# A change to a kernel

A Trainium2 kernel in Tile. Each change is traced through the code before it is run; then its result is given, and at the end why.

## The inputs

From the reference program:

~~~python
D_MODEL = 1024
BATCH = 1
SEQ = 512
DEPTH = 1
CONV_WIDTH = D_MODEL
CONV_SIZE = 31
SSM_WIDTH = D_MODEL // 2
SSM_GROUP = 16
SSM_GROUPS = SSM_WIDTH // SSM_GROUP
SSM_STATE = 64
DT_MIN = 0.001
DT_MAX = 0.1
RMS_EPS = 1e-6
LN_EPS = 1e-5
IN_SPLITS = (2 * CONV_WIDTH, CONV_WIDTH, SSM_WIDTH, SSM_WIDTH, D_MODEL, D_MODEL)
IN_WIDTH = sum(IN_SPLITS)
IN_OFFSETS = [int(v) for v in np.cumsum(IN_SPLITS)[:-1]]
DEPTH_2 = 2
N_EVEN = (DEPTH_2 + 1) // 2
N_ODD = DEPTH_2 // 2
NORM_EPS = 1e-6
D_FF = 2816
CONV_WIDTH_2 = D_MODEL // 2
CONV_GROUPS = 8
CONV_TAPS = 3
RWKV_WIDTH = D_MODEL - CONV_WIDTH_2
RWKV_HEAD = 64
RWKV_HEADS = RWKV_WIDTH // RWKV_HEAD
DECAY_RANK = 32
ICLR_RANK = 32
GATE_RANK = 96
RWKV_GN_EPS = 64e-5
RWKV_SHIFT_COLS = 3 * RWKV_WIDTH + DECAY_RANK + ICLR_RANK + GATE_RANK
EVEN_IN = 3 * CONV_WIDTH_2 + RWKV_SHIFT_COLS
MLA_HEADS = 8
Q_RANK = 384
KV_RANK = 256
NOPE_DIM = 128
ROPE_DIM = 64
V_DIM = 128
QK_DIM = NOPE_DIM + ROPE_DIM
ROPE_THETA = 10000.0
def setup_inputs(seed=0):
    out = dict(first_inputs(seed))
    for name, value in second_inputs(seed + 1).items():
        if name != "x":
            out[name + "_2"] = value
    return out
def setup_inputs(seed=0):
    import zlib
    import numpy as np
    out = dict(_drawn_inputs(seed))
    spreads = {}
    factors = {'conv_ln_bias': 3.199,
     'ssm_lambda_re': 8.0,
     'ssm_b_re': 2.859,
     'ssm_b_im': 2.893,
     'ssm_c_re': 2.885,
     'ssm_c_im': 2.822,
     'b_ssm_glu': 8.0,
     'rwkv_w_up_2': 4.399,
     'rwkv_a0_2': 5.451,
     'rwkv_k_k_2': 5.859,
     'rwkv_k_a_2': 8.0,
     'rwkv_ln_w_2': 8.0,
     'rwkv_ln_b_2': 8.0,
     'mla_q_a_norm_2': 8.0,
     'mla_kv_a_norm_2': 8.0,
     'mla_q_norm_2': 8.0,
     'mla_k_norm_2': 8.0}
    for name, (base, spread) in spreads.items():
        noise = np.random.default_rng([zlib.crc32(name.encode()), seed]).standard_normal(out[name].shape)
        drawn = base * np.exp(spread * noise) if base else spread * noise
        out[name] = __import__('jax').numpy.asarray(drawn.astype(out[name].dtype))
    for name, factor in factors.items():
        out[name] = (out[name] * factor).astype(out[name].dtype)
    return out
~~~

## The kernel

This version passes the check below. Parts that the changes do not touch are left out, as marked.

~~~python
import math
from contextlib import ExitStack
import numpy as np
import concourse.bass as bass
from concourse import mybir
F32 = mybir.dt.float32
R = mybir.dt.float32r
AF = mybir.ActivationFunctionType
ALU = mybir.AluOpType
PSUM = bass.MemoryType.PSUM
T = 512
D = 1024
TWO_PI = 2.0 * math.pi
# ... lines 14 to 18 left out
VEC = {}
_o = 0
for _n, _w in (
    ("pre_g", 8), ("conv_b", 8), ("ln_g", 8), ("ln_b", 8), ("post_g", 8), ("b_glu", 4),
    ("ng", 48), ("conv_w", 248), ("mu", 14), ("w0", 4), ("a0", 4), ("k_k", 4), ("k_a", 4), ("r_k", 4),
    ("gn_w", 4), ("gn_b", 4), ("cw3", 12), ("qan", 3), ("kvan", 2), ("qn", 2), ("kn", 2), ("invf", 1),
):
    VEC[_n] = (_o, _o + _w)
    _o += _w
NVEC = _o
def tiles_kxm(w, cols):
    k = w.shape[0] // 128
    return w.reshape(k, 128, w.shape[1])[:, :, cols].transpose(1, 0, 2)
def pack(inp):
    f = {}
    a = {k: np.asarray(v) for k, v in inp.items()}
    f["xT"] = a["x"][0].T.reshape(8, 128, T).transpose(1, 0, 2)
    def pairs(w, tiles):
        k = w.shape[0] // 128
# ... lines 38 to 44 stand in the diff
    wso = pairs(a["w_ssm_out"][0], [(i,) for i in range(8)])
    f["w_cs"] = np.concatenate([wco, wso], 2)
    f["w_glu"] = pairs(a["w_ssm_glu"][0], [(0, 1, 2, 3)])
    f["w_out"] = pairs(a["w_out"][0], [(2 * i, 2 * i + 1) for i in range(4)])
    def chan(v):
        return v.reshape(-1, 128).T
    vec = np.empty((128, NVEC), np.float32)
    def put(n, v):
        s, e = VEC[n]
        vec[:, s:e] = v
    put("pre_g", chan(a["pre_norm_gain"][0]))
# ... lines 56 to 59 left out
    put("b_glu", chan(a["b_ssm_glu"][0]))
    put("ng", chan(a["norm_gains_2"]))
    put("conv_w", a["conv_w"][0].T.reshape(8, 128, 31).transpose(1, 0, 2).reshape(128, 248))
# ... lines 63 to 66 left out
    put("mu", mu.T)
    for n, src in (("w0", "rwkv_w0_2"), ("a0", "rwkv_a0_2"), ("k_k", "rwkv_k_k_2"), ("k_a", "rwkv_k_a_2"),
                   ("r_k", "rwkv_r_k_2"), ("gn_w", "rwkv_ln_w_2"), ("gn_b", "rwkv_ln_b_2")):
        put(n, chan(a[src][0]))
# ... lines 71 to 73 left out
    for n, src in (("qn", "mla_q_norm_2"), ("kn", "mla_k_norm_2")):
        w = a[src][0]
# ... lines 76 to 78 left out
    f["vec"] = vec
# ... lines 80 to 104 left out
    f["even_out"] = np.stack([outw(slice(0, 4), slice(0, 4)), outw(slice(0, 4), slice(4, 8)),
                              outw(slice(4, 6), slice(0, 8)), outw(slice(6, 8), slice(0, 8))])
    lr, li = a["ssm_lambda_re"][0].T, a["ssm_lambda_im"][0].T
    ld = np.repeat(a["ssm_log_dt"][0][None], 128, 0)
    f["s5p"] = np.concatenate([np.concatenate([lr, lr], 0), np.concatenate([li, li], 0), ld], 1)
    br, bi = (a[n][0].transpose(1, 0, 2).reshape(64, 512) for n in ("ssm_b_re", "ssm_b_im"))
    cr, ci = (a[n][0].transpose(2, 0, 1).reshape(64, 512) for n in ("ssm_c_re", "ssm_c_im"))
    f["s5bc"] = np.concatenate([np.concatenate(p, 0) for p in ((br, bi), (bi, br), (cr, ci), (ci, cr))], 1)
    f["s5d"] = a["ssm_d"][0].T
# ... lines 114 to 118 left out
    return {k: np.ascontiguousarray(v) for k, v in f.items()}
class Prog:
    def __init__(self, ctx, tc, ap):
        self.tc, self.nc, self.ap = tc, tc.nc, ap
        nc = self.nc
# ... lines 124 to 133 stand in the diff
        nc.vector.memset(self.ones, 1.0)
        self.ident = self.const.tile([128, 128], F32, name="ident")
        nc.gpsimd.affine_select(out=self.ident, in_=self.ones, pattern=[[1, 128]], base=0,
                                channel_multiplier=-1, compare_op=ALU.is_equal, fill=0.0)
        self.eps6 = self.const.tile([128, 1], F32, name="eps6")
# ... lines 139 to 141 left out
        self.x = [self.res.tile([128, T], F32, name=f"x{k}") for k in range(8)]
        self.xh = [self.res.tile([128, T], R, name=f"xh{k}") for k in range(8)]
        self.xl = [self.res.tile([128, T], R, name=f"xl{k}") for k in range(8)]
        self.rs = None
        self.ph = None
    def v(self, name, i):
        s = VEC[name][0] + i
        return self.vec[:, s:s + 1]
    def t(self, name, tag="t", shape=(128, T), dt=F32):
# ... lines 151 to 156 stand in the diff
        for o in range(0, n, 1024):
            m = min(1024, n - o)
            raw = self.wr.tile([128, 1024], F32, name="raw", tag="raw")
            h = self.whp.tile([128, 1024], R, name="wh", tag="wh")
            l = self.wlp.tile([128, 1024], R, name="wl", tag="wl")
            nc.sync.dma_start(raw[:, :m], src[:, o:o + m])
            nc.scalar.copy(h[:, :m], raw[:, :m])
            nc.vector.tensor_tensor(out=l[:, :m], in0=raw[:, :m], in1=h[:, :m].bitcast(F32), op=ALU.subtract)
            hs.append(h)
            ls.append(l)
        return hs, ls
    def mm3(self, ps, h, l, off, xh, xl, start=True, stop=True):
        n = len(xh)
        for k in range(n):
            i, o = divmod(off + 128 * k, 1024)
            s = slice(o, o + 128)
            a, b = start and k == 0, stop and k == n - 1
            self.nc.tensor.matmul(ps, h[i][:, s], xh[k], start=a, stop=False)
            self.nc.tensor.matmul(ps, h[i][:, s], xl[k], start=False, stop=False)
            self.nc.tensor.matmul(ps, l[i][:, s], xh[k], start=False, stop=b)
    def split(self, src, hi, lo):
        self.nc.scalar.copy(hi, src)
        self.nc.vector.tensor_tensor(out=lo, in0=src, in1=hi.bitcast(F32), op=ALU.subtract)
    def sumsq(self, src, acc, out=None):
        nc = self.nc
        if acc is None:
            acc = self.t("acc", "acc")
            nc.scalar.activation(acc, src, AF.Square)
        else:
            sq = self.t("sq", "sq")
            nc.scalar.activation(sq, src, AF.Square)
            nc.gpsimd.tensor_tensor(out=acc, in0=acc, in1=sq, op=ALU.add)
        return acc
    def prep(self, k, g, acc):
        nc = self.nc
        nc.scalar.activation(self.xh[k], self.x[k], AF.Copy, scale=g)
        nc.vector.scalar_tensor_tensor(out=self.xl[k], in0=self.x[k], scalar=g, in1=self.xh[k].bitcast(F32),
                                       op0=ALU.mult, op1=ALU.subtract)
# ... lines 195 to 201 stand in the diff
        r = (self.t("rsl", local if local == "rs" else "t") if local else self.res.tile([128, T], F32, name="rs", tag="rs"))
        nc.vector.reciprocal(r, s)
        return r
def gcol(P, L, j, k):
    return P.v("ng", (L * 3 + j) * 8 + k)
def ffn(P, L, j, nxt, out=None):
    nc, tc = P.nc, P.tc
    gu, dn = P.ap["ffn_gu"][L * 2 + j], P.ap["ffn_dn"][L * 2 + j]
    rs = P.rs
    with tc.tile_pool(name=f"f{L}{j}", bufs=2) as ph, tc.tile_pool(name=f"m{L}{j}", bufs=1) as mp:
        P.ph = ph
        mh = [mp.tile([128, T], R, name=f"mh{i}") for i in range(11)]
        ml = [mp.tile([128, T], R, name=f"ml{i}") for i in range(11)]
        acc = None
        for hh in range(2):
            for f in range(11):
                h, l = P.wload(gu[hh * 11 + f], 2048)
                pg = P.ps()
                P.mm3(pg, h, l, 0, P.xh, P.xl)
                pu = P.ps()
                P.mm3(pu, h, l, 1024, P.xh, P.xl)
                gp = P.t("gp", "gp")
                nc.vector.tensor_tensor(out=gp, in0=pg, in1=rs, op=ALU.mult)
                sg = P.t("sg", "sg")
                nc.scalar.activation(sg, gp, AF.Silu)
                up = P.t("up", "up")
                nc.vector.tensor_tensor(out=up, in0=pu, in1=rs, op=ALU.mult)
# ... lines 229 to 231 left out
            for o in range(8):
                h, l = P.wload(dn[hh, o], 1408)
                ps = P.ps()
                P.mm3(ps, h, l, 0, mh, ml)
                nc.vector.scalar_tensor_tensor(out=P.x[o], in0=ps, scalar=0.5, in1=P.x[o],
                                               op0=ALU.mult, op1=ALU.add)
                if hh == 1:
                    if nxt is not None:
                        acc = P.prep(o, gcol(P, *nxt, o), acc)
                    else:
                        nc.sync.dma_start(out[:, o, :], P.x[o])
        if nxt is not None:
            P.rs = P.rstd_of(acc)
def s5_tables(P, mp):
    nc = P.nc
    V = nc.vector
    GP = nc.gpsimd
    sm = P.s5
    n_ = [0]
    def small(m=1):
        n_[0] += 1
        return sm.tile([128, m, 32] if m > 1 else [128, 32], F32, name=f"s5t{n_[0]}")
    def tmp(m=1):
        return sm.tile([128, m, 32] if m > 1 else [128, 32], F32, name="s5x", tag=f"s5x{m}", bufs=12 if m == 1 else 4)
    def tt(out, a, b, op, e=V):
# ... lines 257 to 264 stand in the diff
    V.memset(sgn[0:64], 1.0)
    V.memset(sgn[64:128], -1.0)
    nsgn = sm.tile([128, 1], F32, name="nsgn")
    V.memset(nsgn[0:64], -1.0)
    V.memset(nsgn[64:128], 1.0)
    halfpi = sm.tile([128, 1], F32, name="halfpi")
    V.memset(halfpi, math.pi / 2)
    lr, li, ld = prm[:, 0:32], prm[:, 32:64], prm[:, 64:96]
    dt, lrdt, mag, th = small(), small(), small(), small()
    nc.scalar.activation(dt, ld, AF.Exp)
    tt(lrdt, lr, dt, ALU.mult)
    nc.scalar.activation(mag, lrdt, AF.Exp)
    tt(th, li, dt, ALU.mult)
    n1, r = small(), small()
    V.tensor_scalar(out=n1, in0=th, scalar1=1.0 / TWO_PI, scalar2=MAGIC, op0=ALU.mult, op1=ALU.add)
    V.tensor_scalar(out=n1, in0=n1, scalar1=MAGIC, scalar2=None, op0=ALU.subtract)
    V.scalar_tensor_tensor(out=r, in0=n1, scalar=-PI_C1, in1=th, op0=ALU.mult, op1=ALU.add)
    V.scalar_tensor_tensor(out=r, in0=n1, scalar=-PI_C2, in1=r, op0=ALU.mult, op1=ALU.add)
    V.scalar_tensor_tensor(out=r, in0=n1, scalar=-PI_C3, in1=r, op0=ALU.mult, op1=ALU.add)
    V.tensor_scalar(out=r, in0=r, scalar1=PI_CLAMP, scalar2=-PI_CLAMP, op0=ALU.min, op1=ALU.max)
    ab = small()
    V.scalar_tensor_tensor(out=ab, in0=r, scalar=-1.0, in1=r, op0=ALU.mult, op1=ALU.max)
# ... lines 287 to 293 stand in the diff
    tt(pi[:, 1], mag, sn, ALU.mult)
    ar, ai = pr[:, 1], pi[:, 1]
    am1, den, t1, t2, zr, zi = (small() for _ in range(6))
    V.tensor_scalar(out=am1, in0=ar, scalar1=1.0, scalar2=None, op0=ALU.subtract)
    tt(den, lr, lr, ALU.mult)
    tt(t1, li, li, ALU.mult)
    tt(den, den, t1, ALU.add)
    V.reciprocal(den, den)
    tt(t1, am1, lr, ALU.mult)
    tt(t2, ai, li, ALU.mult)
    tt(t1, t1, t2, ALU.add)
    tt(zr, t1, den, ALU.mult)
    tt(t1, ai, lr, ALU.mult)
    tt(t2, am1, li, ALU.mult)
    tt(t1, t1, t2, ALU.subtract)
    tt(zi, t1, den, ALU.mult)
    V.tensor_scalar(out=zi, in0=zi, scalar1=nsgn, scalar2=None, op0=ALU.mult)
    bb, bbs = (sm.tile([128, 32, 16], F32, name=n) for n in ("s5bb", "s5bbs"))
# ... lines 312 to 323 stand in the diff
        tt(u1, a_r, b_r, ALU.mult)
        tt(u2, a_i, b_i, ALU.mult)
        tt(o_r, u1, u2, ALU.subtract)
        u3, u4 = tmp(m), tmp(m)
        tt(u3, a_r, b_i, ALU.mult)
        tt(u4, a_i, b_r, ALU.mult)
        tt(o_i, u3, u4, ALU.add)
    cmul(pr[:, 2], pi[:, 2], ar, ai, ar, ai, 1)
    p2 = [pr[:, 2], pi[:, 2]]
    cmul(pr[:, 3], pi[:, 3], ar, ai, *p2, 1)
    cmul(pr[:, 4], pi[:, 4], *p2, *p2, 1)
# ... lines 335 to 341 stand in the diff
    mg8 = small()
    tt(mg8, mag, mag, ALU.mult)
    tt(mg8, mg8, mg8, ALU.mult)
    tt(mg8, mg8, mg8, ALU.mult)
    ssn = small()
    V.tensor_scalar(out=ssn, in0=sn, scalar1=sgn, scalar2=None, op0=ALU.mult)
    rot = []
    c, s = cs, ssn
    for i in range(8):
        w, u1, u2 = tmp(), tmp(), tmp()
        c2, s2 = (small(), small()) if i >= 2 else (tmp(), tmp())
        tt(u1, c, c, ALU.mult)
        tt(u2, s, s, ALU.mult)
        tt(c2, u1, u2, ALU.subtract)
        V.scalar_tensor_tensor(out=s2, in0=c, scalar=2.0, in1=s, op0=ALU.mult, op1=ALU.mult)
        tt(u1, c2, c2, ALU.mult)
        tt(u2, s2, s2, ALU.mult)
        tt(w, u1, u2, ALU.add)
        V.tensor_scalar(out=w, in0=w, scalar1=-0.5, scalar2=1.5, op0=ALU.mult, op1=ALU.add)
        tt(c2, c2, w, ALU.mult)
        tt(s2, s2, w, ALU.mult)
        c, s = c2, s2
        if i >= 2:
            rot.append((c, s))
    prr, nspr = small(8), small(8)
    for j in range(8):
        V.tensor_copy(prr[:, j], pr[:, 7 - j])
        V.tensor_copy(nspr[:, j], nspi[:, 7 - j])
    perm = sm.tile([128, 128], F32, name="perm")
    V.tensor_copy(perm[:, 0:64], P.ident[:, 64:128])
    V.tensor_copy(perm[:, 64:128], P.ident[:, 0:64])
    return dict(bc=bc, bb=bb, bbs=bbs, dd=dd, prr=prr, nspr=nspr, spr=spr, npi=npi, mg8=mg8, rot=rot, perm=perm)
def s5_quarter(P, tb, q, u_dram, y_dram):
    nc = P.nc
    V, GP = nc.vector, nc.gpsimd
# ... lines 377 to 397 stand in the diff
    GP.memset(s[:, :, 0:1], 0.0)
    ra = P.t("ra").rearrange("p (g k) -> p g k", g=8)
    for i in range(6):
        m = 1 << i
        cq, sq = (a[:, gs].unsqueeze(2).to_broadcast([128, 8, m]) for a in tb["rot"][i])
        A, B, C, S_ = ra[:, :, 0:m], ra[:, :, m:2 * m], c[:, :, m:2 * m], s[:, :, m:2 * m]
        GP.tensor_tensor(out=A, in0=c[:, :, 0:m], in1=cq, op=ALU.mult)
        GP.tensor_tensor(out=B, in0=s[:, :, 0:m], in1=sq, op=ALU.mult)
        GP.tensor_tensor(out=C, in0=A, in1=B, op=ALU.subtract)
        GP.tensor_tensor(out=A, in0=s[:, :, 0:m], in1=cq, op=ALU.mult)
        GP.tensor_tensor(out=B, in0=c[:, :, 0:m], in1=sq, op=ALU.mult)
# ... lines 409 to 433 stand in the diff
    u = P.t("us").rearrange("p (g k) -> p g k", g=8)
    ud = u_dram[128 * q:128 * q + 128, :].rearrange("(g h) (j k) -> j h g k", h=16, j=8)
    for j in range(8):
# ... lines 437 to 448 stand in the diff
    V.tensor_tensor(out=vs, in0=vs, in1=flat(c), op=ALU.mult)
# ... lines 450 to 456 stand in the diff
    st3, p23, vr3 = (a.rearrange("p (g k) -> p g k", g=8) for a in (st, p2, vr))
# ... lines 458 to 464 stand in the diff
        nc.tensor.matmul(o, w2[:, g, 1:9, :].rearrange("p j h -> p (j h)"), sh[:, g, :], start=False, stop=True)
    yq = P.t("yq").rearrange("p (g k) -> p g k", g=8)
    nc.scalar.copy(flat(yq), py)
    yd = y_dram[128 * q:128 * q + 128, :].rearrange("(g h) (j k) -> j h g k", h=16, j=8)
    for j in range(8):
        nc.sync.dma_start(yd[j], yq[16 * j:16 * j + 16])
GELU_C = math.sqrt(2.0 / math.pi)
def jk(ap):
    return ap.rearrange("p (j k) -> p k j", j=8)
def kj(ap):
    return ap.rearrange("p (k j) -> p k j", j=8)
def block1(P, nxt):
    nc, tc, ap = P.nc, P.tc, P.ap
    V, GP, A = nc.vector, nc.gpsimd, nc.scalar
    TT = V.tensor_tensor
# ... lines 480 to 504 stand in the diff
            for a in range(2):
                ps = P.ps()
# ... lines 507 to 532 stand in the diff
                cu = cup.tile([128, 30 + T], F32, name="cu")
                GP.memset(cu[:, 0:30], 0.0)
                STT(out=cu[:, 30:], in0=vb, scalar=1.0, in1=ca, op0=ALU.add, op1=ALU.mult)
                y = yc[k]
                if k in CONV_POOL:
                    A.activation(y, cu[:, 0:T], AF.Identity, scale=hcw[:, 31 * k:31 * k + 1], bias=P.v("conv_b", k))
                    for j in range(1, 31):
                        w = P.t("cw", "cw")
                        A.activation(w, cu[:, j:j + T], AF.Copy, scale=hcw[:, 31 * k + j:31 * k + j + 1])
                        GP.tensor_tensor(out=y, in0=y, in1=w, op=ALU.add)
                else:
                    V.tensor_scalar(out=y, in0=cu[:, 0:T], scalar1=hcw[:, 31 * k:31 * k + 1],
                                    scalar2=P.v("conv_b", k), op0=ALU.mult, op1=ALU.add)
# ... lines 546 to 569 stand in the diff
            nc.sync.dma_start(y, y_dram[128 * q:128 * q + 128, :])
            A.activation(p, y, AF.Square)
            V.tensor_scalar(out=p, in0=p, scalar1=0.044715, scalar2=1.0, op0=ALU.mult, op1=ALU.add)
            TT(out=p, in0=p, in1=y, op=ALU.mult)
            A.activation(p, p, AF.Tanh, scale=GELU_C)
            STT(out=g, in0=p, scalar=1.0, in1=y, op0=ALU.add, op1=ALU.mult)
            gh, gl = c(f"ygh{q}", R), c(f"ygl{q}", R)
            P.split(g, gh, gl)
            yg.append(g), ygh.append(gh), ygl.append(gl)
# ... lines 579 to 585 stand in the diff
            STT(out=t, in0=t, scalar=1.0, in1=yg[e], op0=ALU.add, op1=ALU.mult)
            TT(out=t, in0=t, in1=zs[e], op=ALU.mult)
# ... lines 588 to 596 stand in the diff
        for k in range(8):
            TT(out=yc[k], in0=yc[k], in1=mean, op=ALU.subtract)
            acc = P.sumsq(yc[k], acc)
        rl = P.rstd_of(acc, D, P.eps5, local=True)
        ch, cl = [], []
        for k in range(8):
# ... lines 603 to 624 stand in the diff
            pco = P.ps()
            P.mm3(pco, h, l, 0, ch, cl)
# ... lines 627 to 633 stand in the diff
        for i in range(4):
            h, l = P.wload(ap["w_out"][i], 2048)
            for a in range(2):
                ps = P.ps()
                P.mm3(ps, h, l, 1024 * a, P.xh, P.xl)
                o = c("og")
                A.activation(o, ps, AF.Copy, scale=P.v("post_g", 2 * i + a))
                acc = P.sumsq(ps, acc)
                og.append(o)
                nc.sync.dma_start(P.x[2 * i + a], ap["xT"][:, 2 * i + a, :])
        rp = P.rstd_of(acc, local=True)
        acc = None
        for k in range(8):
            TT(out=og[k], in0=og[k], in1=rp, op=ALU.mult)
# ... lines 648 to 654 stand in the diff
    nc, tc, ap = P.nc, P.tc, P.ap
    V, GP, A = nc.vector, nc.gpsimd, nc.scalar
    TT, STT, TS = V.tensor_tensor, V.scalar_tensor_tensor, V.tensor_scalar
    MM = nc.tensor.matmul
    rs = P.rs
    with ExitStack() as ctx:
        E = ctx.enter_context
        ph0 = E(tc.tile_pool(name="ev", bufs=1))
        tp = E(tc.tile_pool(name="evt", bufs=29))
        kp = E(tc.tile_pool(name="evk", bufs=7))
        dp = E(tc.tile_pool(name="evd", bufs=2, space=bass.MemoryType.DRAM))
        pools = {"t": tp}
        class PH:
            @staticmethod
            def tile(shape, dt, name, tag):
                return pools.get(tag, ph0).tile(shape, dt, name=name, tag=tag)
        P.ph = PH
        def c(name, shape, dt=F32):
            return ph0.tile(list(shape), dt, name=name)
        def t(name, dt=F32):
            return P.t(name, dt=dt)
        def k4(name):
            return kp.tile([128, 1024], F32, name=name, tag="k4")
        half = c("half", (128, 16))
        for i, n in enumerate(("w0", "a0", "k_a")):
            TS(out=half[:, 4 * i:4 * i + 4], in0=P.vec[:, VEC[n][0]:VEC[n][1]], scalar1=0.5, scalar2=None, op0=ALU.mult)
# ... lines 681 to 697 left out
        GP.affine_select(out=selT, in_=selT, pattern=[[-2, 2], [-1, 2], [0, 64]], base=0, channel_multiplier=1,
                         compare_op=ALU.is_equal, fill=0.0)
        mask = c("mask", (128, 128))
        V.memset(mask, 1.0)
        for h in range(2):
            GP.affine_select(out=mask[64 * h:64 * h + 64, 0:64], in_=mask[64 * h:64 * h + 64, 0:64], pattern=[[1, 64]],
                             base=0, channel_multiplier=-1, compare_op=ALU.is_gt, fill=0.0)
            GP.affine_select(out=mask[64 * h:64 * h + 64, 64:128], in_=mask[64 * h:64 * h + 64, 64:128],
                             pattern=[[1, 64]], base=0, channel_multiplier=-1, compare_op=ALU.is_ge, fill=0.0)
        rst = c("rst", (128, T))
# ... lines 708 to 715 left out
        def proj(i):
            h, l = P.wload(ap["even_in"][i], 2048)
            out = []
            for a in range(2):
                ps = P.ps()
                P.mm3(ps, h, l, 1024 * a, P.xh, P.xl)
                out.append(ps)
            return out
        ptn = [0]
        def shifted(ps, mi, out):
            pt = ph0.tile([128, 1 + T], F32, name="pt", tag="pt", bufs=2)
            GP.memset(pt[:, 0:1], 0.0)
            TT(out=pt[:, 1:], in0=ps, in1=rs, op=ALU.mult)
            GP.tensor_tensor(out=out, in0=pt[:, 0:T], in1=pt[:, 1:], op=ALU.subtract)
            STT(out=out, in0=out, scalar=P.v("mu", mi), in1=pt[:, 1:], op0=ALU.mult, op1=ALU.add)
            return out
        xd = dp.tile([128, 8, T], F32, name="xd", bufs=1)
# ... lines 733 to 735 left out
        pa, pb = proj(0)
        shifted(pa, 12, la)
        A.activation(la[0:32], la[0:32], AF.Tanh)
        shifted(pb, 13, lg)
        A.activation(lg, lg, AF.Tanh, scale=0.5)
# ... lines 741 to 743 left out
        gt, bv, yo = {}, {}, {}
        def prep_half(hf):
            k_, r_, v_, kkr = {}, {}, {}, {}
            for jj, ps in enumerate(proj(1 + 3 * hf)):
                j = 2 * hf + jj
                k_[j] = shifted(ps, 4 + j, t("k"))
            pss = P.ps("kk")
            for jj in range(2):
                j = 2 * hf + jj
                kkr[j] = t("kkr")
                TS(out=kkr[j], in0=k_[j], scalar1=P.v("k_k", j), scalar2=None, op0=ALU.mult)
                sq = t("sq")
                A.activation(sq, kkr[j], AF.Square)
                MM(pss[0:32], sel[:, jj, :], sq, start=jj == 0, stop=jj == 1)
            nr = t("nr")[0:32]
            TS(out=nr, in0=pss[0:32], scalar1=1e-24, scalar2=None, op0=ALU.max)
            A.activation(nr, nr, AF.Sqrt)
            V.reciprocal(nr, nr)
            for jj, ps in enumerate(proj(2 + 3 * hf)):
                j = 2 * hf + jj
                r_[j] = shifted(ps, j, t("r"))
            for jj, ps in enumerate(proj(3 + 3 * hf)):
                j = 2 * hf + jj
                v_[j] = shifted(ps, 8 + j, t("v"))
            ar, bk, pc = {}, {}, {}
            for jj in range(2):
                j = 2 * hf + jj
                js = slice(128 * j, 128 * j + 128)
# ... lines 772 to 774 left out
                A.activation(ld, ps, AF.Tanh, scale=0.5, bias=hw0(j))
                TS(out=ld, in0=ld, scalar1=1.0, scalar2=DECAY_C, op0=ALU.add, op1=ALU.mult)
                V.tensor_tensor_scan(out=L, data0=rst, data1=ld, initial=0.0, op0=ALU.mult, op1=ALU.add)
                GP.tensor_tensor(out=ld, in0=L, in1=ld, op=ALU.subtract)
# ... lines 779 to 781 left out
                A.activation(e3, L, AF.Exp, scale=-1.0)
# ... lines 783 to 787 left out
                A.activation(ta, ps, AF.Tanh, scale=0.5, bias=ha0(j))
# ... lines 789 to 842 left out
            for tt_ in range(1, 32):
                nq = tt_ // 2 + 1
                tmp = ph0.tile([128, 512], F32, name="tmp", tag="tmp", bufs=1)
# ... lines 846 to 852 left out
            for jj in range(2):
# ... lines 854 to 858 left out
                x1 = t("x1")[64:96]
# ... lines 860 to 876 left out
            for jj in range(2):
                j = 2 * hf + jj
                b3 = bk[j].rearrange("p (c a) -> p c a", c=8)
                GP.tensor_tensor(out=b3, in0=b3, in1=pc[j].unsqueeze(2).to_broadcast([128, 8, 128]), op=ALU.mult)
                for g in range(2):
# ... lines 882 to 889 left out
                    u_ = t("uv")
# ... lines 891 to 893 left out
        def chain_half(hf, d):
            for jj in range(2):
                yo[2 * hf + jj] = P.x[4 + jj]
            for cc in range(8):
                g, c4 = cc // 4, cc % 4
                cs = slice(128 * c4, 128 * c4 + 128)
                for jj in range(2):
# ... lines 901 to 907 left out
                    u_, b_, w = d["uv"][j, g], d["bkh"][j, g], d["wt"][j]
# ... lines 909 to 933 left out
        def post_half(hf):
            pv = P.ps("var")
            for jj in range(2):
# ... lines 937 to 940 left out
                sq = t("sq")
# ... lines 942 to 957 left out
        def outp(i, ks, os, done):
            h, l = P.wload(ap["even_out"][i], 2048)
            acc = None
            for n, o in enumerate(os):
# ... lines 962 to 964 left out
                if done:
                    acc = P.prep(o, gcol(P, *nxt, o), acc)
# ... lines 967 to 1002 left out
        acc = outp(3, range(6, 8), range(8), True)
        P.rs = P.rstd_of(acc)
# ... lines 1005 to 1007 left out
def odd(P, nxt):
    nc, tc, ap = P.nc, P.tc, P.ap
    V, GP, A = nc.vector, nc.gpsimd, nc.scalar
    TT, STT, TS = V.tensor_tensor, V.scalar_tensor_tensor, V.tensor_scalar
    MM = nc.tensor.matmul
    rs = P.rs
    with ExitStack() as ctx:
        E = ctx.enter_context
        ph0 = E(tc.tile_pool(name="od", bufs=1))
        tp = E(tc.tile_pool(name="odt", bufs=42))
        ptp = E(tc.tile_pool(name="odp", bufs=1))
        dp = E(tc.tile_pool(name="odd", bufs=1, space=bass.MemoryType.DRAM))
        pools = {"t": tp}
        class PH:
            @staticmethod
            def tile(shape, dt, name, tag):
                return pools.get(tag, ph0).tile(shape, dt, name=name, tag=tag)
        P.ph = PH
        def c(name, shape, dt=F32):
            return ph0.tile(list(shape), dt, name=name)
        def t(name, dt=F32):
            return P.t(name, dt=dt)
# ... lines 1030 to 1035 left out
        ang, n1 = t("ang"), t("n1")
# ... lines 1037 to 1046 left out
        A.activation(ct, n1, AF.Sin, scale=-1.0, bias=hp_)
# ... lines 1048 to 1060 left out
        GP.affine_select(out=neg, in_=neg, pattern=[[-1, 128]], base=0, channel_multiplier=1,
                         compare_op=ALU.is_ge, fill=-1e30)
# ... lines 1063 to 1070 left out
        GP.affine_select(out=sTr, in_=sTr, pattern=[[-2, 4], [-1, 2], [0, 64]], base=0, channel_multiplier=1,
                         compare_op=ALU.is_equal, fill=0.0)
# ... lines 1073 to 1078 left out
        zr = t("zr")
# ... lines 1080 to 1082 left out
        def proj(i):
            h, l = P.wload(ap["odd_in"][i], 2048)
            out = []
            for a in range(2):
                ps = P.ps()
                P.mm3(ps, h, l, 1024 * a, P.xh, P.xl)
                out.append(ps)
            return out
        def normed(pss, g, n):
            cs, acc = [], None
            for ps in pss:
                w = t("cw")
                TT(out=w, in0=ps, in1=rs, op=ALU.mult)
                acc = P.sumsq(w, acc)
# ... lines 1097 to 1115 left out
        TT(out=kg, in0=pe, in1=rs, op=ALU.mult)
# ... lines 1117 to 1123 left out
        def kall():
            pn = P.ps("kst")
            MM(pn[0:32], selp, kpsq[0:64], start=True, stop=False)
            for hf in range(2):
                h, l = P.wload(ap["k_up"][hf], 1024)
                for ii in range(4):
# ... lines 1130 to 1132 left out
                    sq = t("sq")
# ... lines 1134 to 1138 left out
        def kpair(p):
            kh, kl = [], []
            for i in range(3):
                pb = P.ps("kb")
# ... lines 1143 to 1145 left out
                src = kgs[2 * p + i] if i < 2 else t("kro")
# ... lines 1147 to 1151 left out
        def qpair(p):
# ... lines 1153 to 1155 left out
            for i in range(3):
                ps = P.ps()
                P.mm3(ps, h, l, 384 * i, cqh, cql)
                sq = t("sq")
# ... lines 1160 to 1191 left out
        def small(name):
            return ph0.tile([128, 1], F32, name=name, tag=name, bufs=4)
        ofs, oh, ol = [], [], []
        def head(h, K, Q):
# ... lines 1196 to 1199 left out
            pa, pb_ = pth[0], ptl[0]
            for b in range(4):
# ... lines 1202 to 1212 left out
                mx, nb, sm = small("mx"), small("nb"), small("sm")
# ... lines 1214 to 1228 left out
            for k in range(4):
                q0_ = min(128 * k, 256)
                qs = slice(q0_, T)
                va, vb = vh[2 * k + h // 4][:, hs], vl[2 * k + h // 4][:, hs]
# ... lines 1233 to 1248 left out
        for of in ofs:
# ... lines 1250 to 1252 left out
        acc = None
        for o in range(8):
            nc.sync.dma_start(P.x[o], xd[:, o, :])
        for o in range(8):
# ... lines 1257 to 1260 left out
            acc = P.prep(o, gcol(P, *nxt, o), acc)
        P.rs = P.rstd_of(acc)
# ... lines 1263 to 1268 left out
        P = Prog(ctx, tc, ap)
# ... lines 1270 to 1276 left out
def kernel(**inputs):
# ... lines 1278 to 1283 left out
    for name in _ORDER:
        a = packed[name]
        arrays[f"in_{name}_dram"] = a
        args.append(nc.dram_tensor(f"in_{name}_dram", a.shape, mybir.dt.from_np(a.dtype), kind="ExternalInput").ap())
    args.append(nc.dram_tensor("out_0_dram", (128, 8, T), F32, kind="ExternalOutput").ap())
# ... lines 1289 to 1293 left out
~~~

## The check

Each version is built for the chip and then run in the instruction-level simulator with its race detector on. The run must end, and the outputs must be finite and agree with the reference within bounds. A version can fail by a data race, a semaphore race, a deadlock, NaN or inf, wrong values, a read of memory that it has not written, or a refusal by the build. The simulator fills memory that was never written with NaN and refuses most reads of bytes that still belong to an earlier tile. Tile gives a tile its slot at its first write; tiles of one tag take their slots in the order in which the code first writes them, while other ready work may be reordered; a deadlock over slots is found when the kernel is built.

## Change 1, to the kernel above

~~~diff
--- before.py
+++ after.py
@@ -38,7 +38,7 @@
         w4 = w.reshape(k, 128, w.shape[1] // 128, 128).transpose(2, 1, 0, 3)
         return np.stack([np.stack([w4[i] for i in p], 1) for p in tiles]).reshape(len(tiles), 128, -1)
     win = a["w_in"][0]
-    order = [(24, 25), (26, 27)] + [(i, 8 + i) for i in range(8)] + [(28, 29), (30, 31)]
+    order = [(i, 8 + i) for i in range(8)] + [(24 + 2 * i, 25 + 2 * i) for i in range(4)]
     order += [(16 + 2 * i, 17 + 2 * i) for i in range(4)] + [(32 + i, 40 + i) for i in range(8)]
     f["w_in"] = pairs(win, order)
     wco = pairs(a["w_conv_out"][0], [(i,) for i in range(8)])
@@ -124,10 +124,11 @@
         E = ctx.enter_context
         self.const = E(tc.tile_pool(name="const", bufs=1))
         self.res = E(tc.tile_pool(name="res", bufs=1))
-        self.wr = E(tc.tile_pool(name="wr", bufs=4))
+        self.wr = E(tc.tile_pool(name="wr", bufs=3))
         self.whp = E(tc.tile_pool(name="whp", bufs=3))
         self.wlp = E(tc.tile_pool(name="wlp", bufs=3))
-        self.pp = E(tc.tile_pool(name="pp", bufs=8, space=PSUM))
+        self.pp = E(tc.tile_pool(name="pp", bufs=4, space=PSUM))
+        self.sp = E(tc.tile_pool(name="sp", bufs=4, space=PSUM))
         self.vec = self.const.tile([128, NVEC], F32, name="vec")
         nc.gpsimd.dma_start(self.vec, ap["vec"])
         self.ones = self.const.tile([128, 128], F32, name="ones")
@@ -151,6 +152,8 @@
         return self.ph.tile(list(shape), dt, name=name, tag=tag)
     def ps(self, name="mm"):
         return self.pp.tile([128, T], F32, name=name, tag="mm")
+    def side(self, name):
+        return self.sp.tile([128, T], F32, name=name, tag="sd")
     def wload(self, src, n):
         nc = self.nc
         hs, ls = [], []
@@ -195,7 +198,7 @@
         return self.sumsq(self.x[k], acc)
     def rstd_of(self, acc, n=D, eps=None, local=False):
         nc = self.nc
-        ps = self.ps("st")
+        ps = self.side("st")
         nc.tensor.matmul(ps, self.ones, acc, start=True, stop=True)
         s = self.t("s", "s")
         nc.scalar.activation(s, ps, AF.Sqrt, scale=1.0 / n, bias=self.eps6 if eps is None else eps)
@@ -257,8 +260,10 @@
         e.tensor_tensor(out=out, in0=a, in1=b, op=op)
     prm = sm.tile([128, 96], F32, name="s5prm")
     nc.gpsimd.dma_start(prm, P.ap["s5p"])
-    bc = sm.tile([128, 4, 32, 16], F32, name="s5bc")
-    nc.gpsimd.dma_start(bc, P.ap["s5bc"].rearrange("p (a g h) -> p a g h", a=4, g=32))
+    bc = [P.t("s5b") if i < 2 else sm.tile([128, T], F32, name=f"s5c{i}") for i in range(4)]
+    for i in range(4):
+        nc.gpsimd.dma_start(bc[i], P.ap["s5bc"][:, T * i:T * i + T])
+    bc = [x.rearrange("p (g h) -> p g h", g=32) for x in bc]
     dd = sm.tile([16, 32], F32, name="s5d")
     nc.gpsimd.dma_start(dd, P.ap["s5d"])
     sgn = sm.tile([128, 1], F32, name="sgn")
@@ -287,7 +292,9 @@
     sn, cs = small(), small()
     nc.scalar.activation(sn, r, AF.Sin)
     nc.scalar.activation(cs, ab, AF.Sin, scale=-1.0, bias=halfpi)
-    pr, pi = small(9), small(9)
+    def t9(name):
+        return P.t(name)[:, 0:288].rearrange("p (n g) -> p n g", n=9)
+    pr, pi = t9("pr"), t9("pi")
     V.memset(pr[:, 0], 1.0)
     V.memset(pi[:, 0], 0.0)
     tt(pr[:, 1], mag, cs, ALU.mult)
@@ -312,12 +319,12 @@
     tb = P.t("s5tb").rearrange("p (g h) -> p g h", g=32)
     def b3(ap):
         return ap.unsqueeze(2).to_broadcast([128, 32, 16])
-    tt(bb, bc[:, 0], b3(zr), ALU.mult, GP)
-    tt(tb, bc[:, 1], b3(zi), ALU.mult, GP)
+    tt(bb, bc[0], b3(zr), ALU.mult, GP)
+    tt(tb, bc[1], b3(zi), ALU.mult, GP)
     tt(bb, bb, tb, ALU.add, GP)
-    tt(bbs, bc[:, 1], b3(zr), ALU.mult, GP)
+    tt(bbs, bc[1], b3(zr), ALU.mult, GP)
     tb2 = P.t("s5tb2").rearrange("p (g h) -> p g h", g=32)
-    tt(tb2, bc[:, 0], b3(zi), ALU.mult, GP)
+    tt(tb2, bc[0], b3(zi), ALU.mult, GP)
     tt(bbs, bbs, tb2, ALU.subtract, GP)
     def cmul(o_r, o_i, a_r, a_i, b_r, b_i, m):
         u1, u2 = tmp(m), tmp(m)
@@ -335,7 +342,7 @@
     def rep(ap, m):
         return ap.unsqueeze(1).to_broadcast([128, m, 32])
     cmul(pr[:, 5:9], pi[:, 5:9], pr[:, 1:5], pi[:, 1:5], rep(pr[:, 4], 4), rep(pi[:, 4], 4), 4)
-    npi, nspi, spr = small(9), small(9), small(9)
+    npi, nspi, spr = small(9), t9("nspi"), small(9)
     V.tensor_scalar(out=npi, in0=pi, scalar1=-1.0, scalar2=None, op0=ALU.mult)
     V.tensor_scalar(out=nspi, in0=pi, scalar1=nsgn, scalar2=None, op0=ALU.mult)
     V.tensor_scalar(out=spr, in0=pr, scalar1=sgn, scalar2=None, op0=ALU.mult)
@@ -377,21 +384,21 @@
     gs = slice(8 * q, 8 * q + 8)
     def big(name, n=1024):
         return P.ph.tile([128, 1152], F32, name=name, tag="q4")[:, :n]
-    def pw(ap, n0, n1):
+    def outer(out, x0, p0, x1, p1, n0, n1):
         n = n1 - n0
-        return ap[:, n0:n1, gs].rearrange("p n g -> p g n").unsqueeze(3).to_broadcast([128, 8, n, 16])
-    def gh(ap, n):
-        return ap[:, gs, :].unsqueeze(2).to_broadcast([128, 8, n, 16])
+        for i in range(2):
+            o = out[:, 4 * i:4 * i + 4]
+            tmp = P.ph.tile([128, 576], F32, name="tmp", tag="s5o")[:, :64 * n].rearrange("p (g j h) -> p g j h", g=4, j=n)
+            g4 = slice(8 * q + 4 * i, 8 * q + 4 * i + 4)
+            for dst, x, p in ((o, x0, p0), (tmp, x1, p1)):
+                GP.tensor_tensor(
+                    out=dst, in0=x[:, g4, :].unsqueeze(2).to_broadcast([128, 4, n, 16]),
+                    in1=p[:, n0:n1, g4].rearrange("p n g -> p g n").unsqueeze(3).to_broadcast([128, 4, n, 16]), op=ALU.mult)
+            GP.tensor_tensor(out=o, in0=o, in1=tmp, op=ALU.add)
     t1 = big("t1").rearrange("p (g j h) -> p g j h", g=8, j=8)
-    tmp = big("tmp").rearrange("p (g j h) -> p g j h", g=8, j=8)
-    GP.tensor_tensor(out=t1, in0=gh(tb["bb"], 8), in1=pw(tb["prr"], 0, 8), op=ALU.mult)
-    GP.tensor_tensor(out=tmp, in0=gh(tb["bbs"], 8), in1=pw(tb["nspr"], 0, 8), op=ALU.mult)
-    GP.tensor_tensor(out=t1, in0=t1, in1=tmp, op=ALU.add)
+    outer(t1, tb["bb"], tb["prr"], tb["bbs"], tb["nspr"], 0, 8)
     w2 = big("w2", 1152).rearrange("p (g j h) -> p g j h", g=8, j=9)
-    tmp2 = big("tmp2", 1152).rearrange("p (g j h) -> p g j h", g=8, j=9)
-    GP.tensor_tensor(out=w2, in0=gh(tb["bc"][:, 2], 9), in1=pw(tb["spr"], 0, 9), op=ALU.mult)
-    GP.tensor_tensor(out=tmp2, in0=gh(tb["bc"][:, 3], 9), in1=pw(tb["npi"], 0, 9), op=ALU.mult)
-    GP.tensor_tensor(out=w2, in0=w2, in1=tmp2, op=ALU.add)
+    outer(w2, tb["bc"][2], tb["spr"], tb["bc"][3], tb["npi"], 0, 9)
     c = P.t("rc").rearrange("p (g k) -> p g k", g=8)
     s = P.t("rsn").rearrange("p (g k) -> p g k", g=8)
     GP.memset(c[:, :, 0:1], 1.0)
@@ -409,25 +416,26 @@
         GP.tensor_tensor(out=S_, in0=A, in1=B, op=ALU.add)
     m1 = big("m1").rearrange("p (g s) -> p g s", g=8)
     for hf in range(2):
-        ps = P.ps("tr")
+        ps = P.side("tr")
         for i in range(4):
             nc.tensor.transpose(ps[:, 128 * i:128 * i + 128], t1[:, 4 * hf + i].rearrange("p j h -> p (j h)"), P.ident)
         nc.scalar.copy(m1[:, 4 * hf:4 * hf + 4, :].rearrange("p g s -> p (g s)"), ps)
-    kt = P.s5.tile([16, 8, 128], F32, name="kt", tag="kt")
+    tz = big("tz").rearrange("p (g s) -> p g s", g=8)
+    GP.memset(tz, 0.0)
     for hf in range(2):
-        ps = P.ps("kp")
+        kt = P.s5.tile([16, 4, 128], F32, name="kt", tag="kt")
+        ps = P.side("kp")
         for i in range(4):
             g = 4 * hf + i
             nc.tensor.matmul(ps[0:16, 128 * i:128 * i + 128], tb["bb"][:, 8 * q + g, :],
                              w2[:, g, 0:8, :].rearrange("p j h -> p (j h)"), start=True, stop=True)
-        nc.scalar.copy(kt[:, 4 * hf:4 * hf + 4, :].rearrange("p g s -> p (g s)"), ps[0:16, :])
-    for g in range(8):
-        V.scalar_tensor_tensor(out=kt[:, g, 0:16], in0=P.ident[0:16, 0:16], scalar=tb["dd"][:, 8 * q + g:8 * q + g + 1],
-                               in1=kt[:, g, 0:16], op0=ALU.mult, op1=ALU.add)
-    tz = big("tz").rearrange("p (g s) -> p g s", g=8)
-    GP.memset(tz, 0.0)
-    for j in range(8):
-        nc.sync.dma_start(tz[16 * j:16 * j + 16, :, 16 * j:128], kt[:, :, 0:128 - 16 * j])
+        nc.scalar.copy(kt.rearrange("p g s -> p (g s)"), ps[0:16, :])
+        for i in range(4):
+            g = 8 * q + 4 * hf + i
+            V.scalar_tensor_tensor(out=kt[:, i, 0:16], in0=P.ident[0:16, 0:16], scalar=tb["dd"][:, g:g + 1],
+                                   in1=kt[:, i, 0:16], op0=ALU.mult, op1=ALU.add)
+        for j in range(8):
+            nc.sync.dma_start(tz[16 * j:16 * j + 16, 4 * hf:4 * hf + 4, 16 * j:128], kt[:, :, 0:128 - 16 * j])
     d0 = P.t("d0").rearrange("p (g k) -> p g k", g=8)
     GP.tensor_copy(d0, tb["mg8"][:, gs].unsqueeze(2).to_broadcast([128, 8, 64]))
     GP.memset(d0[:, :, 0:1], 0.0)
@@ -437,12 +445,12 @@
         nc.sync.dma_start(u[16 * j:16 * j + 16], ud[j])
     def flat(a):
         return a.rearrange("p g k -> p (g k)")
-    pv = P.ps("pv")
+    pv = P.side("pv")
     for g in range(8):
         nc.tensor.matmul(pv[:, 64 * g:64 * g + 64], m1[:, g, :], u[:, g, :], start=True, stop=True)
     vs = P.t("vs")
     nc.scalar.copy(vs, pv)
-    pw_ = P.ps("pvs")
+    pw_ = P.side("pvs")
     nc.tensor.matmul(pw_, tb["perm"], vs, start=True, stop=True)
     vr = P.t("vr")
     V.tensor_tensor(out=vr, in0=pw_, in1=flat(s), op=ALU.mult)
@@ -450,7 +458,7 @@
     V.tensor_tensor(out=vs, in0=vs, in1=vr, op=ALU.add)
     st = P.t("st5")
     V.tensor_tensor_scan(out=st, data0=flat(d0), data1=vs, initial=0.0, op0=ALU.mult, op1=ALU.add)
-    p2 = P.ps("pss")
+    p2 = P.side("pss")
     nc.tensor.matmul(p2, tb["perm"], st, start=True, stop=True)
     sh = P.t("sh").rearrange("p (g k) -> p g k", g=8)
     GP.memset(sh[:, :, 0:1], 0.0)
@@ -458,7 +466,7 @@
     V.tensor_tensor(out=vr3[:, :, 0:63], in0=p23[:, :, 0:63], in1=s[:, :, 0:63], op=ALU.mult)
     V.tensor_tensor(out=st3[:, :, 0:63], in0=st3[:, :, 0:63], in1=c[:, :, 0:63], op=ALU.mult)
     V.tensor_tensor(out=sh[:, :, 1:64], in0=st3[:, :, 0:63], in1=vr3[:, :, 0:63], op=ALU.subtract)
-    py = P.ps("py")
+    py = P.side("py")
     for g in range(8):
         o = py[:, 64 * g:64 * g + 64]
         nc.tensor.matmul(o, tz[:, g, :], u[:, g, :], start=True, stop=False)
@@ -480,25 +488,27 @@
     STT = V.scalar_tensor_tensor
     with ExitStack() as ctx:
         E = ctx.enter_context
-        ph0 = E(tc.tile_pool(name="b1", bufs=2))
-        tp = E(tc.tile_pool(name="b1t", bufs=10))
+        ph0 = E(tc.tile_pool(name="b1", bufs=1))
+        mp = E(tc.tile_pool(name="b1m", bufs=3))
+        zp = E(tc.tile_pool(name="b1z", bufs=12))
         dp = E(tc.tile_pool(name="dr", bufs=1, space=bass.MemoryType.DRAM))
         u_dram = dp.tile([512, T], F32, name="u_dram")
         y_dram = dp.tile([512, T], F32, name="y_dram")
-        pools = {"t": tp}
+        pools = {}
+        bufs = {"sq": 2, "cw": 2}
         class PH:
             @staticmethod
             def tile(shape, dt, name, tag):
-                if tag in ("s", "rs"):
-                    return ph0.tile(shape, dt, name=name, tag=tag, bufs=1)
-                return pools.get(tag, ph0).tile(shape, dt, name=name, tag=tag)
+                if tag in pools:
+                    return pools[tag].tile(shape, dt, name=name, tag=tag)
+                return ph0.tile(shape, dt, name=name, tag=tag, bufs=bufs.get(tag, 1))
         P.ph = PH
         def c(name, dt=F32):
             return pools["c"].tile([128, T], dt, name=name, tag="c")
-        hcw = ph0.tile([128, 248], F32, name="hcw", bufs=1)
-        V.tensor_scalar(out=hcw, in0=P.vec[:, VEC["conv_w"][0]:VEC["conv_w"][1]], scalar1=0.5, scalar2=None, op0=ALU.mult)
-        hbg = ph0.tile([128, 4], F32, name="hbg", bufs=1)
-        V.tensor_scalar(out=hbg, in0=P.vec[:, VEC["b_glu"][0]:VEC["b_glu"][1]], scalar1=0.5, scalar2=None, op0=ALU.mult)
+        def z_(name, dt=F32):
+            return zp.tile([128, T], dt, name=name, tag="z")
+        def m_(name):
+            return mp.tile([128, T], F32, name=name, tag="m")
         def proj(i):
             h, l = P.wload(ap["w_in"][i], 2048)
             out = []
@@ -507,26 +517,31 @@
                 P.mm3(ps, h, l, 1024 * a, P.xh, P.xl)
                 out.append(ps)
             return out
+        for k in range(8):
+            nc.scalar.dma_start(P.x[k], ap["xT"][:, k, :])
+        pre = proj_first(P, ap["w_in"][0])
         acc = None
         for k in range(8):
-            nc.sync.dma_start(P.x[k], ap["xT"][:, k, :])
-            acc = P.prep(k, P.v("pre_g", k), acc)
+            acc = P.sumsq(P.x[k], acc)
         rs = P.rstd_of(acc, local="rs")
+        hcw = ph0.tile([128, 248], F32, name="hcw")
+        V.tensor_scalar(out=hcw, in0=P.vec[:, VEC["conv_w"][0]:VEC["conv_w"][1]], scalar1=0.5, scalar2=None, op0=ALU.mult)
+        hbg = ph0.tile([128, 4], F32, name="hbg")
+        V.tensor_scalar(out=hbg, in0=P.vec[:, VEC["b_glu"][0]:VEC["b_glu"][1]], scalar1=0.5, scalar2=None, op0=ALU.mult)
         yc = P.x
-        with tc.tile_pool(name="s5", bufs=1) as s5p, tc.tile_pool(name="b1q", bufs=5) as q4, \
-                tc.tile_pool(name="b1cu", bufs=2) as cup:
+        zs, zc = [], []
+        sacc = ph0.tile([128, T], F32, name="sacc")
+        with tc.tile_pool(name="s5", bufs=1) as s5p, tc.tile_pool(name="b1q", bufs=4) as q4, \
+                tc.tile_pool(name="b1cu", bufs=3) as cup, tc.tile_pool(name="b1t", bufs=10) as tp, \
+                tc.tile_pool(name="b1o", bufs=1) as op_:
             P.s5 = s5p
             pools["q4"] = q4
+            pools["t"] = tp
+            pools["s5o"] = op_
             tb = s5_tables(P, None)
-            for i in range(2):
-                for a, ps in enumerate(proj(i)):
-                    u = P.t("u")
-                    TT(out=jk(u), in0=kj(ps), in1=kj(rs), op=ALU.mult)
-                    q = 2 * i + a
-                    nc.sync.dma_start(u_dram[128 * q:128 * q + 128, :], u)
-            for k in range(8):
-                pa, pb = proj(2 + k)
-                vb, ca = P.t("vb"), P.t("ca")
+            def pair(k):
+                pa, pb = pre if k == 0 else proj(k)
+                vb, ca = m_("vb"), m_("ca")
                 TT(out=vb, in0=pb, in1=rs, op=ALU.mult)
                 A.activation(vb, vb, AF.Tanh, scale=0.5)
                 TT(out=ca, in0=pa, in1=rs, op=ALU.mult)
@@ -546,24 +561,46 @@
                     for j in range(1, 31):
                         STT(out=y, in0=cu[:, j:j + T], scalar=hcw[:, 31 * k + j:31 * k + j + 1], in1=y,
                             op0=ALU.mult, op1=ALU.add)
-            for q in range(4):
-                s5_quarter(P, tb, q, u_dram, y_dram)
-        pools["c"] = E(tc.tile_pool(name="b1c", bufs=26))
-        zs = []
-        for i in range(2):
-            for a, ps in enumerate(proj(10 + i)):
-                z, sz = P.t("z"), c(f"zs{2 * i + a}")
-                TT(out=z, in0=ps, in1=rs, op=ALU.mult)
-                A.activation(z, z, AF.Silu)
-                V.tensor_scalar(out=jk(sz), in0=kj(z), scalar1=0.25, scalar2=None, op0=ALU.mult)
-                zs.append(sz)
-        zc = []
-        for i in range(4):
-            for a, ps in enumerate(proj(12 + i)):
-                z = c(f"zc{2 * i + a}")
-                TT(out=z, in0=ps, in1=rs, op=ALU.mult)
-                A.activation(z, z, AF.Silu)
-                zc.append(z)
+            def u_(i):
+                for a, ps in enumerate(proj(8 + i)):
+                    u = P.t("u")
+                    TT(out=jk(u), in0=kj(ps), in1=kj(rs), op=ALU.mult)
+                    q = 2 * i + a
+                    nc.sync.dma_start(u_dram[128 * q:128 * q + 128, :], u)
+            def zs_(i):
+                for a, ps in enumerate(proj(10 + i)):
+                    z, sz = m_("z"), z_("zs")
+                    TT(out=z, in0=ps, in1=rs, op=ALU.mult)
+                    A.activation(z, z, AF.Silu)
+                    V.tensor_scalar(out=jk(sz), in0=kj(z), scalar1=0.25, scalar2=None, op0=ALU.mult)
+                    zs.append(sz)
+            def zc_(i):
+                for a, ps in enumerate(proj(12 + i)):
+                    z = z_("zc")
+                    TT(out=z, in0=ps, in1=rs, op=ALU.mult)
+                    A.activation(z, z, AF.Silu)
+                    zc.append(z)
+            fill = [lambda: u_(0), lambda: u_(1), lambda: zs_(0), lambda: zs_(1)] + [lambda i=i: zc_(i) for i in range(4)]
+            for k in range(8):
+                pair(k)
+                fill[k]()
+                if 2 <= k < 6:
+                    s5_quarter(P, tb, k - 2, u_dram, y_dram)
+            for k in range(8):
+                if k == 1:
+                    GP.tensor_tensor(out=sacc, in0=yc[0], in1=yc[1], op=ALU.add)
+                elif k > 1:
+                    GP.tensor_tensor(out=sacc, in0=sacc, in1=yc[k], op=ALU.add)
+        pools["c"] = E(tc.tile_pool(name="b1c", bufs=29))
+        del pools["t"]
+        pools["t"] = E(tc.tile_pool(name="b1t2", bufs=4))
+        gt = []
+        for o in range(8):
+            for ps in proj(16 + o):
+                g = c("gate")
+                TT(out=g, in0=ps, in1=rs, op=ALU.mult)
+                A.activation(g, g, AF.Tanh, scale=0.5)
+                gt.append(g)
         yg, ygh, ygl = [], [], []
         for q in range(4):
             y, p, g = P.t("y5"), P.t("p5"), c(f"yg{q}")
@@ -579,7 +616,7 @@
         h, l = P.wload(ap["w_glu"][0], 2048)
         sh, sl = [], []
         for e in range(4):
-            ps = P.ps()
+            ps = P.side("glu")
             P.mm3(ps, h, l, 512 * e, ygh, ygl)
             t = P.t("gt")
             A.activation(t, ps, AF.Tanh, scale=0.25, bias=hbg[:, e:e + 1])
@@ -588,9 +625,8 @@
             a, b = c(f"sah{e}", R), c(f"sal{e}", R)
             P.split(t, a, b)
             sh.append(a), sl.append(b)
-        p1 = P.ps("ln1")
-        for k in range(8):
-            nc.tensor.matmul(p1, P.ones, yc[k], start=k == 0, stop=k == 7)
+        p1 = P.side("ln1")
+        nc.tensor.matmul(p1, P.ones, sacc, start=True, stop=True)
         mean = P.t("mean")
         A.activation(mean, p1, AF.Copy, scale=1.0 / D)
         acc = None
@@ -603,22 +639,12 @@
             TT(out=yc[k], in0=yc[k], in1=rl, op=ALU.mult)
             A.activation(yc[k], yc[k], AF.Silu, scale=P.v("ln_g", k), bias=P.v("ln_b", k))
             TT(out=yc[k], in0=yc[k], in1=zc[k], op=ALU.mult)
-            a, b = c(f"cah{k}", R), c(f"cal{k}", R)
+            f = z_ if k < 6 else c
+            a, b = f(f"cah{k}", R), f(f"cal{k}", R)
             P.split(yc[k], a, b)
             ch.append(a), cl.append(b)
-        def gates(o):
-            out = []
-            for ps in proj(16 + o):
-                g = P.t("gate")
-                TT(out=g, in0=ps, in1=rs, op=ALU.mult)
-                A.activation(g, g, AF.Tanh, scale=0.5)
-                out.append(g)
-            return out
-        gt = gates(0)
         for o in range(8):
-            gc_, gs_ = gt
-            if o < 7:
-                gt = gates(o + 1)
+            gc_, gs_ = gt[2 * o], gt[2 * o + 1]
             h, l = P.wload(ap["w_cs"][o], 1536)
             pss = P.ps()
             P.mm3(pss, h, l, 1024, sh, sl)
@@ -627,7 +653,6 @@
             STT(out=kj(gs_), in0=kj(gs_), scalar=1.0, in1=jk(pss), op0=ALU.add, op1=ALU.mult)
             STT(out=gc_, in0=gc_, scalar=1.0, in1=pco, op0=ALU.add, op1=ALU.mult)
             TT(out=P.x[o], in0=gc_, in1=gs_, op=ALU.add)
-        for o in range(8):
             A.activation(P.xh[o], P.x[o], AF.Copy, scale=0.5)
             STT(out=P.xl[o], in0=P.x[o], scalar=0.5, in1=P.xh[o].bitcast(F32), op0=ALU.mult, op1=ALU.subtract)
         og, acc = [], None
@@ -648,7 +673,18 @@
             TT(out=P.x[k], in0=og[k], in1=P.x[k], op=ALU.add)
             acc = P.prep(k, gcol(P, *nxt, k), acc)
         P.rs = P.rstd_of(acc)
-CONV_POOL = (0, 3, 6)
+def proj_first(P, src):
+    nc = P.nc
+    h, l = P.wload(src, 2048)
+    out = [P.ps(), P.ps()]
+    for k in range(8):
+        nc.scalar.activation(P.xh[k], P.x[k], AF.Copy, scale=P.v("pre_g", k))
+        nc.vector.scalar_tensor_tensor(out=P.xl[k], in0=P.x[k], scalar=P.v("pre_g", k), in1=P.xh[k].bitcast(F32),
+                                       op0=ALU.mult, op1=ALU.subtract)
+    for a in range(2):
+        P.mm3(out[a], h, l, 1024 * a, P.xh, P.xl)
+    return out
+CONV_POOL = (1, 4)
 EVEN_IN = ["even_in", "lora", "g_up", "even_out"]
 DECAY_C = -0.5 * math.exp(-0.5)
 def even(P, nxt):
~~~

### Trace

**Step 1. Hunks in order.**
- `pack`: reorders the `w_in` pairs.
- Pools: `wr` 4→3, `pp` 8→4, new PSUM pool `sp` with 4; `side` uses tag "sd".
- `rstd_of`: its PSUM tile moves to `side`.
- `s5_tables`: `bc` becomes four tiles (two of tag "t", two in `sm`); `pr`, `pi`, `nspi` become tag "t" views.
- `s5_quarter`: `outer` with half-size `tmp` (tag "s5o"); `kt` halved to [16,4,128]; side PSUM.
- `block1`: new pools `mp`, `zp`, `b1o`, `b1t2`; `b1t` moved to the inner `with`; `ph0` bufs 1; x loads on the ACT queue; `proj_first`; quarters interleaved with the pairs; gates moved forward; `sacc`; cah/cal partly in `zp`; the xh/xl writes fused into the output loop; `CONV_POOL` is (1, 4).

**Step 2. Weight order.** The new list gives 0..7 = (i, 8+i), 8..11 = (24,25),(26,27),(28,29),(30,31), then 12..15 and 16..23 as before. `pair(k)` uses `proj(k)`, `u_` uses `proj(8 + i)` = 24..27, `zs_` uses `proj(10 + i)` = 28..31, `zc_` 12.., gates 16... All match the former channels.

**Step 3. PSUM.** Each tile is [128,512] fp32, one bank; 4+4 = 8 banks. Does 4 in `pp` starve block1? `pre` holds two until `pair(0)`; between come only `rstd_of` (side) and the tables (no matmul). `ffn` holds pg and pu. In `odd`, `normed` reads each `ps` once by `TT(out=w, in0=ps, in1=rs...)`, so releases do not depend on later tiles; `kall` holds `pn` plus passing tiles. The bodies of `chain_half`, `head` and parts of `post_half` are left out; how many "mm" tiles they hold at once is not visible.

**Step 4. Start of block1.** `nc.scalar.dma_start(P.x[k], ...)` is an ACT-issued copy. `proj_first` writes xh and xl with the arithmetic that `prep` had; `sumsq` reads `P.x[k]` separately. `yc = P.x` is first overwritten in `pair`, traced after those reads, so the tile dependency orders it. `acc`, `s`, `rs`, `sq` resolve through `ph0` while `pools` is empty. `acc` now has one slot: the second `acc` (layer norm) follows the first one's ones-matmul, likewise the third and fourth. `rs` has its own tag and outlives the inner pools.

**Step 5. Tables.** Is every "t" view live only inside its pool, and are 10 slots enough? First writes: two `s5b`, `pr`, `pi`, `s5tb`, `s5tb2`, `nspi`: 7. `s5bc` is 128×2048, so columns T·i..T·i+T are the former plane i. `pr[:, 0]` and [:,1] are set, `cmul` fills 2, 3, 4 and 5:9; 288 = 9·32. The returned dict keeps `prr`, `nspr`, `spr`, `npi`, all in `sm`, and `bc`, of which the quarters read only [2] and [3], in `sm`. Nothing reads a recycled view.

**Step 6. Quarters.** `outer` with n=8: i=0 covers groups 8q..8q+3, i=1 8q+4..8q+7; `tmp` is 64·8=512 of 576. With n=9 it is exactly 576. Both products are written before the add; `p[:, n0:n1, g4]` is in range for 8 and 9 rows. One s5o slot simply serialises the halves. GpSimd operands are all SBUF.
Tag q4: t1, w2, m1, tz = 4 slots; the next t1 follows the transposes of the last.
`kt`, hf=1: `g = 8 * q + 4 * hf + i` indexes dd; tz groups 4..7 get kt 0..3. `GP.memset(tz, 0.0)` precedes the DMAs, and the second kt waits on the first's DMAs through the slot.
Tag "t" per quarter: rc, rsn, ra, d0, us, vs, vr, st5, sh, yq = 10, which fits 10 even if all stay live.
Side tiles: two tr, two kp, pv, pvs, pss, py, each drained by a later op not needing a fifth.
q=0 runs at k=2, after `u_(0)` and `u_(1)` at k=0 and 1 wrote all four u_dram blocks; q=3 runs at k=5. Good.

**Step 7. Sums.** `sacc` is yc0+yc1, then +yc[2..7], so one ones-matmul gives the same mean up to rounding. The later `yc[k] - mean` writes are ordered behind those reads.

**Step 8. c slots (29).** Gates 16, then yg, ygh, ygl for four q: 28. sah0 takes the last. sal0 needs one: `STT(out=t, ..., in1=yg[e])` frees yg0 before the split. sah1 takes yg1's. sal1 must wait for ygh/ygl, free only after the e=3 `mm3`. Does that matmul need sal1? It needs a "sd" slot (four exist, glu takes four) and ygh; no. The e=3 Tanh needs a "t" slot, but the matmul does not. So no cycle. Later 16+8+4 = 28 with cah6..cal7; `og` follows the gates' release.

**Step 9. t slots (4).** y5 and p5 per q, gt0..gt3, then mean after gt0 is split, then rl, rp. No chain holds five.

**Step 10. z slots (12).** zs 4 + zc 8 fill the pool. The glu loop frees the four zs. At trip k, zc[k] is freed and two tiles are wanted: k=0 leaves 3, k=1 2, k=2 1, k=3 0. At k=4 one is free and two are wanted. Deadlock? cal4 can take zc5's slot, freed by `TT(out=yc[5], in0=yc[5], in1=zc[5]...)`, later in the code. That chain (subtract, rl, Silu, multiply) needs no z tile. cah5 and cal5 take zc6's and zc7's slots, likewise; k=6 and 7 allocate from c, which has room. In all 12 wanted against 12 freed. First writes of the same tag keep code order; the k=5..7 work on ACT and Vector is ready and may pass the blocked splits. It closes, though it leans on that reordering.

**Step 11. Output loop.** `P.xh[o]` is now rewritten inside the loop. Do later trips read xh? `pss` uses sh/sl, `pco` uses ch/cl; the gate projections ran earlier. `P.x[o]` was split into ch/cl beforehand. `gt[2 * o], gt[2 * o + 1]` are the pair of `proj(16 + o)`.

**Step 12. SBUF bytes in the widest phase.** const ≈2736, res 25·2048=51200, weights 9·4096=36864: 90800. ph0: acc 2048, sq 4096, cw 4096, s 2048, rs 2048, hcw 992, hbg 32, sacc 2048 = 17408. mp 6144, zp 24576: 138928. s5: 29 smalls 3712, npi/spr 2304, prr/nspr 2048, temps 1536+2048, prm 384, s5c 4096, dd 128, scalars 96, bb/bbs 4096, perm 512, kt 2048 = 23008. q4 18432, cu 6528, t 20480, s5o 2304. Total 209680. The Trainium skill's SBUF page gives about 208 KiB usable: about 3,100 bytes spare. The later phase, 59392+8192, is smaller than 70752.

**Step 13. Weighing.** No fault was found in the printed lines. The riskiest new access is the reuse of zc slots for cah/cal; `f = z_ if k < 6 else c` closes it at exactly 12. Remaining risks, in order: a slot deadlock in the unseen `even`/`odd` PSUM use with four banks, then the tight SBUF total. The forecast is a pass.

Verdict before the run: it passes the check (chance of passing: 79 in 100).

### Result

The version passed the check.

## Why change 1 passed

A near version deadlocked:

~~~text
DeadlockException: Deadlock detected!
Tile cal6_3452 (needed by I-3454, InstTensorTensor from kernel.py::182) is waiting for a slot of tag 'c' of pool 'b1c' (bufs=25); all of that tag's slots are held by cah6_3451, gate_2735, gate_2738, gate_2803, gate_2806, gate_2871, gate_2874, gate_2939, gate_2942, gate_3007, gate_3010, gate_3075, gate_3078, gate_3143, gate_3146, gate_3211, gate_3214, sah0_3298, sah1_3319, sah2_3340, sah3_3361, sal0_3299, sal1_3320, sal2_3341, sal3_3362.
[cut]
~~~

From that version to this one:

~~~diff
--- before.py
+++ after.py
@@ -592,5 +592,5 @@
                 elif k > 1:
                     GP.tensor_tensor(out=sacc, in0=sacc, in1=yc[k], op=ALU.add)
-        pools["c"] = E(tc.tile_pool(name="b1c", bufs=25))
+        pools["c"] = E(tc.tile_pool(name="b1c", bufs=29))
         del pools["t"]
         pools["t"] = E(tc.tile_pool(name="b1t2", bufs=4))
~~~

The deciding place is tag "c". `g = c("gate")` now makes all 16 gates before the output loop. The splits add 8 sah/sal tiles, and `f = z_ if k < 6 else c` adds cah6, cal6, cah7 and cal7: 28 in all.

None is released early. A gate's last read, and sh/sl's last use in `P.mm3(pss, h, l, 1024, sh, sl)`, lie in that loop. Every `P.mm3(pco, h, l, 0, ch, cl)` reads all eight ch/cl, cal7 included. So 28 slots must be held at once, and `bufs=29` leaves one over.

The near version had 25. Its message lists 16 gates, 8 sah/sal and cah6, exactly 25, with cal6 waiting; the gate readers that would free a slot wait for cal6. The only differing line is that count. The rule comes from the code's lifetimes, with the message confirming it.

The yg stage can also reach 28 (16 + 12) if every gate is written first. The near run got past it with 25, although the code writes all 16 gates before yg0 and tiles of one tag are first written in code order; the message does not show how.

On a chip. No chip run of this version is shown, and a pass in the simulator leaves that open.

The trace in hindsight. Step 8 decided it: "16+8+4 = 28 with cah6..cal7" is the set that `bufs=29` has to hold, with one slot over, and the near message counts 25 of those 28. It did not spell out that each pco product needs all of ch/cl, which is why nothing frees sooner. Step 13 named the zc slots as the riskiest place; the near run broke at tag "c" instead. One detail of step 8 is too strong: sal1 need not wait for ygh/ygl, because the e=2 `STT(out=t, ..., in1=yg[e])` needs no "c" tile and frees yg2 before the e=3 product; the conclusion that there is no cycle stands. The pass settles the z-slot reordering of step 10, the SBUF fit of step 12 (though not the exact margin), and the four-bank doubt of step 3, which rested on left-out bodies of `even` and `odd`.

To carry over. When a change makes tiles of one tag earlier than the loop that reads them, count every tile of that tag held at the first matmul that needs the last of them, and compare that count with `bufs`.
